# A change to a kernel

A Trainium2 kernel in Tile. Each change is traced through the code before it is run; then its result is given, and at the end why.

## The reference

~~~python
import numpy as np
def setup_inputs():
    B, S, N, D = (16, 4096, 2048, 512)
    return {'x': np.random.randn(B, S, D).astype(np.float32), 'indices': np.sort(np.stack([np.random.choice(S, N, replace=False) for _ in range(B)]), axis=1).astype(np.int64), 'w': np.random.randn(D, D).astype(np.float32)}
def reference(x, indices, w):
    B, S, D = x.shape
    N = indices.shape[1]
    b_idx = np.arange(B)[:, None]
    gathered = x[b_idx, indices, :].copy()
    cs = np.cumsum(gathered, axis=1)
    return np.matmul(cs, w).astype(np.float32)
import numpy as _np_drawn
_drawn = setup_inputs
def setup_inputs():
    _np_drawn.random.seed(137565180)
    return _drawn()
~~~

## The kernel

This version passes the check below.

~~~python
from contextlib import ExitStack
import concourse.bass as bass
import concourse.tile as tile
from concourse import bass_utils, mybir
from concourse._compat import with_exitstack
P = 128
FP32 = mybir.dt.float32
FP16 = mybir.dt.float16
U32 = mybir.dt.uint32
class Lane:
    def __init__(self, eng):
        self.eng = eng
        self.seen = {}
    def need(self, sem, value):
        if value > 0 and self.seen.get(sem.num, 0) < value:
            self.eng.wait_ge(sem, value)
            self.seen[sem.num] = value
@with_exitstack
def kernel_body(
    ctx: ExitStack,
    tc: tile.TileContext,
    x: bass.AP,
    indices: bass.AP,
    w: bass.AP,
    out: bass.AP,
):
    nc = tc.nc
    B, S, D = x.shape
    N = indices.shape[1]
    R = 2
    Q = P // R
    DC = D // P
    NT = N // P
    T = B * NT
    G = T // R
    GB = NT // R
    KI = T // P
    FIRST = 2 * R
    NG = 16
    NH = 4
    NA = 4
    NB = 2
    NC = 4
    NO = 8
    LOOP = 4
    AH = 2
    assert D == 512 and N % (R * P) == 0 and T % P == 0
    x_flat = x.rearrange("b s d -> (b s) d")
    const = ctx.enter_context(tc.tile_pool(name="const", bufs=1))
    ps = ctx.enter_context(tc.tile_pool(name="ps", bufs=1, space=bass.MemoryType.PSUM))
    idx_first = const.tile([P, FIRST, 2], U32)
    idx64 = const.tile([P, KI, 2 * P], U32)
    idxf = const.tile([P, KI, P], FP32)
    idxg = const.tile([P, KI, P], U32)
    w32 = const.tile([P, DC, D], FP32)
    w16 = const.tile([P, DC, D], FP16)
    ut = const.tile([P, R, Q], FP16)
    ident = const.tile([P, P], FP32)
    zeros = const.tile([P, D], FP16)
    spare = const.tile([P, 1], FP16)
    g32 = [const.tile([P, R, D], FP32, name=f"g32_{i}") for i in range(NG // R)]
    g16 = [const.tile([P, R, D], FP16, name=f"g16_{i}") for i in range(NH)]
    cst = [const.tile([P, DC, R, P], FP16, name=f"cst{i}") for i in range(NC)]
    ob = [const.tile([P, R, D], FP32, name=f"ob{i}") for i in range(NO)]
    pa = [ps.tile([P, DC, R, Q], FP32, name=f"pa{i}") for i in range(NA)]
    pb = [ps.tile([P, R, D], FP32, name=f"pb{i}") for i in range(NB)]
    ctx.enter_context(tc.tile_critical(no_gpsimd_drain=True))
    def sem(name):
        return tc.alloc_semaphore(name)
    s_z, s_ut, s_wc, s_if, s_pt, s_prep, s_c0, s_c1 = (
        sem(f"s_{n}") for n in ("z", "ut", "wc", "if", "pt", "prep", "c0", "c1")
    )
    s_first = [sem(f"s_first{k}") for k in range(2)]
    s_w = [sem(f"s_w{c}") for c in range(DC)]
    s_idx = [sem(f"s_idx{k}") for k in range(KI)]
    s_el = [sem(f"s_el{j}") for j in range(R)]
    s_ol = [sem(f"s_ol{j}") for j in range(R)]
    s_g = [sem(f"s_g{i}") for i in range(NG)]
    s_o = [sem(f"s_o{i}") for i in range(NO)]
    s_c = sem("s_c")
    s_a = sem("s_a")
    s_d = sem("s_d")
    s_b = sem("s_b")
    s_e = sem("s_e")
    pool, pe, dve, act, sp = (
        Lane(e) for e in (nc.gpsimd, nc.tensor, nc.vector, nc.scalar, nc.sync)
    )
    def gather(t):
        g, r = divmod(t, R)
        if g >= NG // R:
            pool.need(s_c0, R)
            pool.need(s_c, g - NG // R)
        if t < FIRST:
            pool.need(s_first[g], 16)
            ap = idx_first[:, t, 0:1]
        else:
            pool.need(s_prep, t // P + 1)
            ap = idxg[:, t // P, t % P : t % P + 1]
        nc.gpsimd.indirect_dma_start(
            out=g32[g % (NG // R)][:, r, :],
            out_offset=None,
            in_=x_flat,
            in_offset=bass.IndirectOffsetOnAxis(ap=ap, axis=0),
            element_offset=(t // NT) * S * D,
        ).then_inc(s_g[t % NG], 16)
    def cast(g):
        for t in range(R * g, R * g + R):
            act.need(s_g[t % NG], 16 * (t // NG + 1))
        act.need(s_a, R * (g - NH + 1))
        nc.scalar.copy(out=g16[g % NH][:], in_=g32[g % (NG // R)][:]).then_inc(s_c, 1)
    def cast_tile(t, done):
        g, r = divmod(t, R)
        act.need(s_g[t % NG], 16 * (t // NG + 1))
        act.need(s_a, R * (g - NH + 1))
        nc.scalar.copy(out=g16[g % NH][:, r], in_=g32[g % (NG // R)][:, r]).then_inc(done, 1)
    def sums(t, first=0):
        g, r = divmod(t, R)
        if isinstance(first, int):
            if g in (0, G - 1):
                pe.need(s_c1 if g else s_c0, r + 1)
            else:
                pe.need(s_c, g)
            pe.need(s_ut, 4)
            pe.need(s_d, t - NA + 1)
        elif r == 0:
            nc.tensor.wait_ge(s_c, first + g)
        for c in range(DC):
            mm = nc.tensor.matmul(
                out=pa[t % NA][:, c],
                lhsT=g16[g % NH][:, r, c * P : (c + 1) * P],
                rhs=ut[:],
                start=(c == 0),
                stop=(c == DC - 1),
            )
        mm.then_inc(s_a, 1)
    def carry(t):
        g, r = divmod(t, R)
        dve.need(s_b, R * (g - NC + 1))
        dve.need(s_a, t + 1)
        dst = cst[g % NC][:, :, :, r * Q : (r + 1) * Q]
        if t % NT == 0:
            nc.vector.tensor_copy(out=dst, in_=pa[t % NA][:]).then_inc(s_d, 1)
            return
        e = (r - 1) % R
        last = cst[(t - 1) // R % NC][:, :, R - 1, e * Q + Q - 1 : e * Q + Q]
        dve.need(s_d, t)
        nc.vector.tensor_tensor(
            out=dst,
            in0=pa[t % NA][:],
            in1=last.unsqueeze(2).broadcast_to([P, DC, R, Q]),
            op=mybir.AluOpType.add,
        ).then_inc(s_d, 1)
    def project(g, j, first=0):
        if isinstance(first, int):
            pe.need(s_wc, DC)
            pe.need(s_d, R * (g + 1))
            pe.need(s_e, g - NB + 1)
        elif j == 0:
            nc.tensor.wait_ge(s_d, R * first + R * (g + 1))
            nc.tensor.wait_ge(s_e, first + (g - NB + 1))
        for c in range(DC):
            mm = nc.tensor.matmul(
                out=pb[g % NB][:, j],
                lhsT=cst[g % NC][:, c, j, :],
                rhs=w16[:, c, :],
                start=(c == 0),
                stop=(c == DC - 1),
            )
        mm.then_inc(s_b, 1)
    def drain(g):
        act.need(s_o[g % NO], 16 * (g // NO))
        act.need(s_b, R * (g + 1))
        nc.scalar.copy(out=ob[g % NO][:], in_=pb[g % NB][:]).then_inc(s_e, 1)
    def store(g):
        b, h = divmod(g, GB)
        dst = out[b, h * R * P : (h + 1) * R * P, :].rearrange("(p j) d -> p j d", j=R)
        sp.need(s_e, g + 1)
        nc.sync.dma_start(out=dst, in_=ob[g % NO][:]).then_inc(s_o[g % NO], 16)
    def drain_last(j, lane, copy):
        g = G - 1
        lane.need(s_o[g % NO], 16 * (g // NO))
        lane.need(s_b, R * g + j + 1)
        copy(out=ob[g % NO][:, j], in_=pb[g % NB][:, j]).then_inc(s_el[j], 1)
    def store_last():
        b, h = divmod(G - 1, GB)
        dst = out[b, h * R * P : (h + 1) * R * P, :].rearrange("(p j) d -> p j d", j=R)
        for j in range(R):
            sp.need(s_el[j], 1)
            nc.sync.dma_start(out=dst[:, j], in_=ob[(G - 1) % NO][:, j]).then_inc(s_ol[j], 16)
    with nc.allow_non_contiguous_dma(reason="a few indices, one per partition"):
        for k, eng in enumerate((nc.sync, nc.scalar)):
            t = k * R
            eng.dma_start(
                out=idx_first[:, t : t + R, :],
                in_=indices[0, t * P : (t + R) * P]
                .bitcast(U32)
                .rearrange("(t p w) -> p t w", p=P, w=2),
            ).then_inc(s_first[k], 16)
    idx_rows = indices.bitcast(U32).rearrange("b (t q) -> (b t) q", q=2 * P)
    for k in range(KI):
        nc.sync.dma_start(
            out=idx64[:, k, :], in_=idx_rows[k * P : (k + 1) * P, :]
        ).then_inc(s_idx[k], 16)
    for c in range(DC):
        nc.sync.dma_start(out=w32[:, c, :], in_=w[c * P : (c + 1) * P, :]).then_inc(s_w[c], 16)
    for g in range(G - 1):
        store(g)
    store_last()
    for g in range(G - NO, G - 1):
        sp.need(s_o[g % NO], 16 * (g // NO + 1))
    for j in range(R):
        sp.need(s_ol[j], 16)
    nc.gpsimd.memset(ident[:], 1.0).then_inc(s_ut, 1)
    nc.gpsimd.memset(ut[:], 1.0).then_inc(s_ut, 1)
    pool.need(s_ut, 2)
    nc.gpsimd.affine_select(
        out=ident[:],
        in_=ident[:],
        compare_op=mybir.AluOpType.is_equal,
        fill=0.0,
        base=0,
        pattern=[[-1, P]],
        channel_multiplier=1,
    ).then_inc(s_ut, 1)
    nc.gpsimd.affine_select(
        out=ut[:],
        in_=ut[:],
        compare_op=mybir.AluOpType.is_ge,
        fill=0.0,
        base=0,
        pattern=[[1, R], [R, Q]],
        channel_multiplier=-1,
    ).then_inc(s_ut, 1)
    for t in range(T):
        gather(t)
    nc.gpsimd.drain()
    def busy(n):
        pe.need(s_z, 1)
        for _ in range(n):
            nc.tensor.matmul(
                out=pb[NB - 1][:, R - 1], lhsT=zeros[:, :P], rhs=zeros[:], start=True, stop=True
            )
    nc.vector.memset(zeros[:], 0.0).then_inc(s_z, 1)
    for k in range(KI):
        dve.need(s_idx[k], 16)
        nc.vector.tensor_copy(out=idxf[:, k, :], in_=idx64[:, k, 0::2]).then_inc(s_if, 1)
    busy(9)
    for k in range(KI):
        pe.need(s_ut, 3)
        pe.need(s_if, k + 1)
        nc.tensor.transpose(
            out=pb[k % NB][:, 0, :P], in_=idxf[:, k, :], identity=ident[:]
        ).then_inc(s_pt, 1)
    busy(10)
    for k in range(KI):
        dve.need(s_pt, k + 1)
        nc.vector.tensor_copy(out=idxg[:, k, :], in_=pb[k % NB][:, 0, :P]).then_inc(s_prep, 1)
    for c in range(DC // 2, DC):
        dve.need(s_w[c], 16)
        nc.vector.tensor_copy(out=w16[:, c, :], in_=w32[:, c, :]).then_inc(s_wc, 1)
    for t in range(T):
        carry(t)
    drain_last(0, dve, nc.vector.tensor_copy)
    def step(g, first=0):
        for j in range(R):
            project(g, j, first)
            if not isinstance(first, int) or g + AH < G:
                sums(R * (g + AH) + j, first)
    for t in range(R):
        sums(t)
    pe.need(s_prep, KI)
    for j in range(R):
        project(0, j)
        sums(R + j)
    for t in range(2 * R, R * (AH + 1)):
        sums(t)
    for g in range(1, LOOP):
        step(g)
    with nc.tensor.Fori(LOOP, G - LOOP, LOOP) as first:
        for g in range(LOOP):
            step(g, first)
    for g in range(G - LOOP, G - AH - 1):
        step(g)
    project(G - 3, 0)
    project(G - 3, 1)
    sums(T - 2)
    project(G - 2, 0)
    sums(T - 1)
    project(G - 2, 1)
    project(G - 1, 0)
    project(G - 1, 1)
    act.need(s_z, 1)
    nc.scalar.copy(out=spare[:], in_=zeros[:, :1])
    for c in range(DC // 2):
        act.need(s_w[c], 16)
        nc.scalar.copy(out=w16[:, c, :], in_=w32[:, c, :]).then_inc(s_wc, 1)
    for t in range(R):
        cast_tile(t, s_c0)
    for g in range(1, AH + 1):
        cast(g)
    for g in range(G - 1):
        if g + AH + 1 < G - 1:
            cast(g + AH + 1)
        elif g + AH + 1 == G - 1:
            for t in range(T - R, T):
                cast_tile(t, s_c1)
        drain(g)
    drain_last(1, act, nc.scalar.copy)
_INS = ['x', 'indices', 'w']
_OUTS = [((16, 2048, 512), 'float32')]
def kernel(**inputs):
    import numpy as _np
    import concourse.bacc as _bacc
    import concourse.tile as _tile
    from concourse import mybir as _mybir
    from concourse.bass_utils import run_bass_kernel_spmd as _run
    nc = _bacc.Bacc("TRN2", target_bir_lowering=False, num_devices=1)
    arrays, args = {}, []
    for name in _INS:
        a = _np.ascontiguousarray(inputs[name])
        if a.dtype.kind in "iu":
            a = a.astype(_np.int64)
        arrays[f"in_{name}_dram"] = a
        args.append(nc.dram_tensor(f"in_{name}_dram", a.shape, _mybir.dt.from_np(a.dtype), kind="ExternalInput").ap())
    for i, (shape, dtype) in enumerate(_OUTS):
        dt = _mybir.dt.from_np(_np.dtype(dtype))
        args.append(nc.dram_tensor(f"out_{i}_dram", shape, dt, kind="ExternalOutput").ap())
    with _tile.TileContext(nc) as tc:
        kernel_body(tc, *args)
    r = _run(nc, [arrays], core_ids=[0])
    got = tuple(r.results[0][f"out_{i}_dram"] for i in range(len(_OUTS)))
    return got[0]
~~~

## The check

Each version is built for the chip and then run in the instruction-level simulator with its race detector on. The run must end, and the outputs must be finite and agree with the reference within bounds. A version can fail by a data race, a semaphore race, a deadlock, NaN or inf, wrong values, a read of memory that it has not written, or a refusal by the build. The simulator fills memory that was never written with NaN and refuses most reads of bytes that still belong to an earlier tile. Tile gives a tile its slot at its first write; tiles of one tag take their slots in the order in which the code first writes them, while other ready work may be reordered; a deadlock over slots is found when the kernel is built.

## Change 1, to the kernel above

~~~diff
--- before.py
+++ after.py
@@ -38,13 +38,12 @@
     FIRST = 2 * R
     NG = 16
     NH = 4
-    NA = 4
+    NA = 2
     NB = 2
     NC = 4
     NO = 8
-    LOOP = 4
     AH = 2
-    assert D == 512 and N % (R * P) == 0 and T % P == 0
+    assert R == 2 and D == 512 and N % (R * P) == 0 and T % P == 0
     x_flat = x.rearrange("b s d -> (b s) d")
     const = ctx.enter_context(tc.tile_pool(name="const", bufs=1))
     ps = ctx.enter_context(tc.tile_pool(name="ps", bufs=1, space=bass.MemoryType.PSUM))
@@ -54,7 +53,7 @@
     idxg = const.tile([P, KI, P], U32)
     w32 = const.tile([P, DC, D], FP32)
     w16 = const.tile([P, DC, D], FP16)
-    ut = const.tile([P, R, Q], FP16)
+    ut = const.tile([P, R, P], FP16)
     ident = const.tile([P, P], FP32)
     zeros = const.tile([P, D], FP16)
     spare = const.tile([P, 1], FP16)
@@ -62,7 +61,7 @@
     g16 = [const.tile([P, R, D], FP16, name=f"g16_{i}") for i in range(NH)]
     cst = [const.tile([P, DC, R, P], FP16, name=f"cst{i}") for i in range(NC)]
     ob = [const.tile([P, R, D], FP32, name=f"ob{i}") for i in range(NO)]
-    pa = [ps.tile([P, DC, R, Q], FP32, name=f"pa{i}") for i in range(NA)]
+    pa = [ps.tile([P, DC, R, P], FP32, name=f"pa{i}") for i in range(NA)]
     pb = [ps.tile([P, R, D], FP32, name=f"pb{i}") for i in range(NB)]
     ctx.enter_context(tc.tile_critical(no_gpsimd_drain=True))
     def sem(name):
@@ -106,58 +105,44 @@
     def cast(g):
         for t in range(R * g, R * g + R):
             act.need(s_g[t % NG], 16 * (t // NG + 1))
-        act.need(s_a, R * (g - NH + 1))
         nc.scalar.copy(out=g16[g % NH][:], in_=g32[g % (NG // R)][:]).then_inc(s_c, 1)
     def cast_tile(t, done):
         g, r = divmod(t, R)
         act.need(s_g[t % NG], 16 * (t // NG + 1))
-        act.need(s_a, R * (g - NH + 1))
         nc.scalar.copy(out=g16[g % NH][:, r], in_=g32[g % (NG // R)][:, r]).then_inc(done, 1)
-    def sums(t, first=0):
+    def sums(t):
         g, r = divmod(t, R)
-        if isinstance(first, int):
-            if g in (0, G - 1):
-                pe.need(s_c1 if g else s_c0, r + 1)
-            else:
-                pe.need(s_c, g)
-            pe.need(s_ut, 4)
-            pe.need(s_d, t - NA + 1)
-        elif r == 0:
-            nc.tensor.wait_ge(s_c, first + g)
+        if g in (0, G - 1):
+            pe.need(s_c1 if g else s_c0, r + 1)
+        else:
+            pe.need(s_c, g)
+        pe.need(s_d, g - NA + 1)
         for c in range(DC):
             mm = nc.tensor.matmul(
-                out=pa[t % NA][:, c],
+                out=pa[g % NA][:, c] if r == 0 else pa[g % NA][:, c, :, Q:],
                 lhsT=g16[g % NH][:, r, c * P : (c + 1) * P],
-                rhs=ut[:],
-                start=(c == 0),
-                stop=(c == DC - 1),
+                rhs=ut[:] if r == 0 else ut[:, :, :Q],
+                start=(r == 0 and c * R * P % D == 0),
+                stop=(r == R - 1 and (c + 1) * R * P % D == 0),
             )
-        mm.then_inc(s_a, 1)
-    def carry(t):
-        g, r = divmod(t, R)
-        dve.need(s_b, R * (g - NC + 1))
-        dve.need(s_a, t + 1)
-        dst = cst[g % NC][:, :, :, r * Q : (r + 1) * Q]
-        if t % NT == 0:
-            nc.vector.tensor_copy(out=dst, in_=pa[t % NA][:]).then_inc(s_d, 1)
+        if r == R - 1:
+            mm.then_inc(s_a, 1)
+    def carry(g):
+        dve.need(s_a, g + 1)
+        dst = cst[g % NC]
+        if g % GB == 0:
+            nc.vector.tensor_copy(out=dst[:], in_=pa[g % NA][:]).then_inc(s_d, 1)
             return
-        e = (r - 1) % R
-        last = cst[(t - 1) // R % NC][:, :, R - 1, e * Q + Q - 1 : e * Q + Q]
-        dve.need(s_d, t)
+        last = cst[(g - 1) % NC][:, :, R - 1, P - 1 : P]
+        dve.need(s_d, g)
         nc.vector.tensor_tensor(
-            out=dst,
-            in0=pa[t % NA][:],
-            in1=last.unsqueeze(2).broadcast_to([P, DC, R, Q]),
+            out=dst[:],
+            in0=pa[g % NA][:],
+            in1=last.unsqueeze(2).broadcast_to([P, DC, R, P]),
             op=mybir.AluOpType.add,
         ).then_inc(s_d, 1)
-    def project(g, j, first=0):
-        if isinstance(first, int):
-            pe.need(s_wc, DC)
-            pe.need(s_d, R * (g + 1))
-            pe.need(s_e, g - NB + 1)
-        elif j == 0:
-            nc.tensor.wait_ge(s_d, R * first + R * (g + 1))
-            nc.tensor.wait_ge(s_e, first + (g - NB + 1))
+    def project(g, j):
+        pe.need(s_d, min(g + 1 + j, G))
         for c in range(DC):
             mm = nc.tensor.matmul(
                 out=pb[g % NB][:, j],
@@ -166,10 +151,10 @@
                 start=(c == 0),
                 stop=(c == DC - 1),
             )
-        mm.then_inc(s_b, 1)
+        if j == R - 1 or g == G - 1:
+            mm.then_inc(s_b, 1)
     def drain(g):
-        act.need(s_o[g % NO], 16 * (g // NO))
-        act.need(s_b, R * (g + 1))
+        act.need(s_b, g + 1)
         nc.scalar.copy(out=ob[g % NO][:], in_=pb[g % NB][:]).then_inc(s_e, 1)
     def store(g):
         b, h = divmod(g, GB)
@@ -179,7 +164,7 @@
     def drain_last(j, lane, copy):
         g = G - 1
         lane.need(s_o[g % NO], 16 * (g // NO))
-        lane.need(s_b, R * g + j + 1)
+        lane.need(s_b, g + j + 1)
         copy(out=ob[g % NO][:, j], in_=pb[g % NB][:, j]).then_inc(s_el[j], 1)
     def store_last():
         b, h = divmod(G - 1, GB)
@@ -228,7 +213,7 @@
         compare_op=mybir.AluOpType.is_ge,
         fill=0.0,
         base=0,
-        pattern=[[1, R], [R, Q]],
+        pattern=[[1, R], [R, P]],
         channel_multiplier=-1,
     ).then_inc(s_ut, 1)
     for t in range(T):
@@ -251,42 +236,37 @@
         nc.tensor.transpose(
             out=pb[k % NB][:, 0, :P], in_=idxf[:, k, :], identity=ident[:]
         ).then_inc(s_pt, 1)
-    busy(10)
+    busy(5)
     for k in range(KI):
         dve.need(s_pt, k + 1)
         nc.vector.tensor_copy(out=idxg[:, k, :], in_=pb[k % NB][:, 0, :P]).then_inc(s_prep, 1)
     for c in range(DC // 2, DC):
         dve.need(s_w[c], 16)
         nc.vector.tensor_copy(out=w16[:, c, :], in_=w32[:, c, :]).then_inc(s_wc, 1)
-    for t in range(T):
-        carry(t)
+    for g in range(G):
+        carry(g)
     drain_last(0, dve, nc.vector.tensor_copy)
-    def step(g, first=0):
-        for j in range(R):
-            project(g, j, first)
-            if not isinstance(first, int) or g + AH < G:
-                sums(R * (g + AH) + j, first)
+    pe.need(s_ut, 4)
     for t in range(R):
         sums(t)
     pe.need(s_prep, KI)
+    pe.need(s_wc, DC)
     for j in range(R):
         project(0, j)
         sums(R + j)
     for t in range(2 * R, R * (AH + 1)):
         sums(t)
-    for g in range(1, LOOP):
-        step(g)
-    with nc.tensor.Fori(LOOP, G - LOOP, LOOP) as first:
-        for g in range(LOOP):
-            step(g, first)
-    for g in range(G - LOOP, G - AH - 1):
-        step(g)
+    for g in range(1, G - AH - 1):
+        for j in range(R):
+            sums(R * (g + AH) + j)
+            project(g, j)
     project(G - 3, 0)
     project(G - 3, 1)
     sums(T - 2)
     project(G - 2, 0)
     sums(T - 1)
     project(G - 2, 1)
+    pe.need(s_e, G - NB)
     project(G - 1, 0)
     project(G - 1, 1)
     act.need(s_z, 1)
@@ -299,6 +279,7 @@
     for g in range(1, AH + 1):
         cast(g)
     for g in range(G - 1):
+        act.need(s_o[g % NO], 16 * (g // NO))
         if g + AH + 1 < G - 1:
             cast(g + AH + 1)
         elif g + AH + 1 == G - 1:
~~~

### Trace

1. The diff, hunk by hunk.
 - Constants: `NA` goes from 4 to 2, `LOOP` is removed, and an assert on `R == 2` is added.
 - `ut` becomes `[P, R, P]` and `pa` becomes `[P, DC, R, P]`, fp32.
 - `cast`, `cast_tile`: the `s_a` waits are dropped (`g16` reuse).
 - `sums`: `pa` is indexed by group, with new start/stop flags; `s_a` counts groups; the `s_d` wait is `g - NA + 1`.
 - `carry`: one per group, with no `s_b` wait; `s_d` counts groups.
 - `project`: the wait is now `min(g + 1 + j, G)` on `s_d`, the `s_e` wait is dropped, and `s_b` counts groups, except that group 127 increments it twice.
 - `drain`, `drain_last`: new `s_b` counts; the `s_o` wait moves into the ACT loop.
 - `affine_select` pattern is `[[1, R], [R, P]]`; `busy(10)` becomes `busy(5)`.
 - PE order: the device loop is unrolled, `sums` comes before `project` in it, and one `s_e` wait stands before group 127.

2. Sizes. T=256, G=128, GB=8. `pa` takes 4·2·128·4 = 4096 bytes, two banks, times 2 makes 4 banks. `pb` takes two banks, times 2 makes 4. All 8 banks are used and fit. SBUF grows by 256 bytes for `ut`.

3. Are the sums right? `ut[p,a,b]` is 1 where a+2b ≥ p, so position n=2b+a of 256 includes rows p ≤ n of tile 0. Tile 1 covers n ≥ 128, b from 64 on, with `ut[:, :, :Q]` into `pa[..., c, :, Q:]`; both have shape [P,2,64]. Row 2p+j matches the store's `(p j)`. The arithmetic agrees.

4. Do the flags keep the accumulation? One c slice is 1024 bytes. Start falls at c=0 and c=2 of r=0, the first matmul in each bank. c=1 and c=3 find clear bits and overwrite. r=1 finds set bits and adds. The Trainium skill's PSUM page describes this idiom: `first_mm` only on the first matmul in the bank, disjoint columns for the rest.

5. Is `g16` reuse still ordered? `cast(4)` follows `drain(0)` on ACT, which waits for `s_b` ≥ 1, incremented by `project(0,1)`, issued after `sums(0)` and `sums(1)`. The skill's TensorE page says that matmuls complete in program order. A middle trip: `cast(g+3)` follows `drain(g-1)`, and so follows the sums of group g-1, the slot's former reader. The last, group 127, follows `drain(123)`. Closed.

6. Is `cst` reuse ordered? `carry(4)` waits for `s_a` ≥ 5, i.e. `sums(9)`, issued in trip g=2 after both projections of groups 0 and 1. `carry(127)` follows `sums(255)`, after `project(123)`. The carry column is n=255, `[:, :, 1, 127:128]`, read after `s_d` ≥ g. `pa` reuse has `s_d` ≥ g-1, which frees the slot of group g-2. All three close.

7. Can the new `s_d` wait in `project` be met? `pe.need(s_d, min(g + 1 + j, G))` asks for `s_d` ≥ g+2 at j=1, i.e. carry(g+1) complete, which needs both sums of group g+1 to have been issued before. The PE start is:
 - `sums(0)`, `sums(1)`: `s_a` becomes 1 at r=1.
 - `project(0,0)`: `s_d` ≥ 1. `carry(0)` needs `s_a` ≥ 1. Met.
 - `sums(2)`: g=1, r=0, so no increment of `s_a`.
 - `project(0,1)`: min(2,128) = 2, so PE waits for `s_d` ≥ 2.
 - `sums(3)`: comes after that wait.

8. Can anything else bring `s_d` to 2? Only `carry` increments it, once per group. `carry(1)` issues `dve.need(s_a, g + 1)`, hence `s_a` ≥ 2. That increment comes only from `if r == R - 1: mm.then_inc(s_a, 1)` in `sums(3)`. Could `need` drop the PE wait? Earlier calls gave values -1 and 0 from `sums`, which emit nothing, and 1 from `project(0,0)`; `seen` is 1, so a real wait for 2 is emitted. The kernel is in a critical section with hand-written waits on each engine. PE waits for DVE and DVE waits for a PE matmul behind the wait: a cycle on every schedule.

9. Do other trips have the same cycle? Trip g=1: `sums(6)`, `project(1,0)`, `sums(7)`, `project(1,1)` needs `s_d` ≥ 3, and `sums(5)` is already issued, so it would be met. Trip 124 needs `s_d` ≥ 126 at j=1, available. `project(125,1)` needs 127, with sums of 126 issued. `project(126,1)` needs 128 and stands after `sums(T - 1)`. Only `project(0,1)` is caught, because that prologue loop projects first and sums second.

10. Is `pb` reuse ordered without `s_e`? `project(g)` in the main loop follows `sums` of group g+2, whose `s_c` ≥ g+2 means `cast(g+2)`, after `drain(g-2)` on ACT's strict FIFO. For g=124, `cast(126)` stands after `drain(122)`: closed. For g=125, `project(G - 3, 0)` comes before `sums(T - 2)`. The newest ACT fact is `cast(126)`, issued in iteration 123 before `drain(123)`, which reads `pb[1]`. Its `s_d` wait speaks of DVE only. So `project(125)` writes `pb[1]` without an order against `drain(123)`. `project(126,0)` against `drain(124)` has the same gap: `s_c1` ≥ 1 precedes that drain. This is a data race near the end of the run.

11. Remaining places. `drain(g)` waits for `s_b` ≥ g+1; the last needs 128 and 129, and group 127 increments twice, to 129. The `s_o` wait still stands before each drain. The new operands are matmul outputs in PSUM and a DVE add with one PSUM input, both legal.

12. Weighing. The race of step 10 lies at group 125, while the cycle of steps 7 and 8 stops PE in group 0 on every schedule, after which DVE, ACT, SP and Pool starve. No build refusal shows. The forecast is that the run hangs at `project(0, 1)`, before the tail is reached.

Verdict before the run: it deadlocks (chance of passing: 3 in 100).

### Result

The version deadlocked.

~~~text
DeadlockException: Deadlock detected!
simulate(): machine quiescent with 41 timeline(s) still parked — deadlock:
  core 0 I-110: parked on SemWait { wait: SyncWait { sync_type: semaphore, id: 148, ant_name: Some("s_e"), wait_mode: sem_ge_imm, wait_value: Some(1), wait_reg: None }, receive_overhead_ns: 0 }
  core 0 I-1310: parked on SemWait { wait: SyncWait { sync_type: semaphore, id: 145, ant_name: Some("s_a"), wait_mode: sem_ge_imm, wait_value: Some(2), wait_reg: None }, receive_overhead_ns: 11 }
  core 0 I-1702: parked on SemWait { wait: SyncWait { sync_type: semaphore, id: 146, ant_name: Some("s_d"), wait_mode: sem_ge_imm, wait_value: Some(2), wait_reg: None }, receive_overhead_ns: 29 }
~~~

## Trying a fix

Steps 7 and 8 found this: `I-1702` is PE's `s_d` ≥ 2 in `project(0, 1)`, `I-1310` is `carry(1)` wanting `s_a` ≥ 2, and `I-110` is `store(0)` wanting `s_e` ≥ 1. Put sums first; also restore the tail `s_e` waits missed in step 10.

~~~diff
--- before.py
+++ after.py
@@ -253,6 +253,6 @@
     pe.need(s_wc, DC)
     for j in range(R):
+        sums(R + j)
         project(0, j)
-        sums(R + j)
     for t in range(2 * R, R * (AH + 1)):
         sums(t)
@@ -261,7 +261,9 @@
             sums(R * (g + AH) + j)
             project(g, j)
+    pe.need(s_e, G - NB - 2)
     project(G - 3, 0)
     project(G - 3, 1)
     sums(T - 2)
+    pe.need(s_e, G - NB - 1)
     project(G - 2, 0)
     sums(T - 1)
~~~

`sums(3)` now stands before the wait for `s_d` ≥ 2, so `carry(1)` can run. The tail waits ask for `s_e` ≥ 124 and 125, supplied by `drain(123)` and `drain(124)`, whose projections are already issued, so they add no cycle. They order both `pb` slots; groups 2 to 124 remain ordered through `s_c`. The remaining risk is an implicit ordering the detector does not accept, which seems small. Chance of passing: 90 in 100.

The patched version passed the check.

The run confirms that with `sums(R + j)` first the prologue no longer blocks; the patched version was not run on a chip. The patch cures the cycle. It gives up the prologue overlap in which `project(0, 0)` could be issued before `cast(1)` was done. By the code, asking only for `s_d` ≥ 1 in `project(0, 1)` would also break the cycle, since `carry(0)` writes all of group 0. No run tested the two tail `s_e` waits alone, so their need rests on the code.

## Why change 1 failed

The deciding rule comes from the code: a wait may not depend on an increment issued behind it on the same engine's stream. Before the change, the group 0 wait in `project` asked only for the carries of that group's own tiles, whose sums were already issued. The waits are explicit semaphore waits in the program, and the Trainium skill's page on debugging hangs names an unsatisfiable set of semaphore waits as a usual cause, so a chip would hang too (not run).

The trace in hindsight. The forecast was right. Steps 7 and 8 decided it, and they hold.

Recounted: the `need` values for `s_d` before the wait are -1, 0 and 1; `s_b` ends at 127 + 2 = 129; `cast(126)` stands in the ACT iteration g=123, before `drain(123)`.

Step 10's second fault, `project(125)` and `project(126)` writing `pb` without an order against `drain(123)` and `drain(124)`, was never reached in the failing run, and no run tested it alone. The patched version does not have it: `pe.need(s_e, G - NB - 2)` is 124 and `pe.need(s_e, G - NB - 1)` is 125, exactly those two drains. The first result settles the cycle only; the doubts closed in steps 3 to 6 are supported by the patched version, which keeps those lines.

To carry over. When a hand-written wait gets a threshold that looks one group ahead, count the increments already issued at each call site, prologue included, because a loop whose sums run two groups ahead (`AH`) can satisfy it while a prologue that projects before it has issued the next group's last sum cannot.
